# A change to a kernel

A Trainium2 kernel in raw Bass. Each change is traced through the code before it is run; then its result is given, and at the end why.

## The inputs

From the reference program:

~~~python
D_MODEL = 1024
BATCH = 1
SEQ = 512
DEPTH = 2
D_FF = 4 * D_MODEL
NORM_EPS = 1e-6
N_EVEN = (DEPTH + 1) // 2
N_ODD = DEPTH // 2
GDN_HEADS = 8
GDN_HEAD_DIM = 64
GDN_WIDTH = GDN_HEADS * GDN_HEAD_DIM
GDN_CONV = 4
GDN_CHUNK = 64
SC_WIDTH = D_MODEL - GDN_WIDTH
SC_CONV = 3
EVEN_IN = 4 * GDN_WIDTH + 2 * GDN_HEADS + 3 * SC_WIDTH
NSA_HEADS = 16
NSA_HEAD_DIM = D_MODEL // NSA_HEADS
NSA_KV_GROUPS = 4
NSA_HPG = NSA_HEADS // NSA_KV_GROUPS
NSA_KV_WIDTH = NSA_KV_GROUPS * NSA_HEAD_DIM
CMP_BLOCK = 32
CMP_STRIDE = 16
CMP_HIDDEN = 256
SEL_BLOCK = 64
N_SELECT = 16
WINDOW = 512
Q_BLOCK = 128
ODD_IN = NSA_HEADS * NSA_HEAD_DIM + 6 * NSA_KV_WIDTH + 3 * NSA_HEADS
ROPE_THETA = 500000.0
ROPE_DIM = NSA_HEAD_DIM // 4
N_HEADS = D_MODEL // 128
QK_NOPE_DIM = 64
QK_ROPE_DIM = 32
QK_HEAD_DIM = QK_NOPE_DIM + QK_ROPE_DIM
V_HEAD_DIM = 64
ATTN_WIDTH = N_HEADS * V_HEAD_DIM
Q_LORA_RANK = D_MODEL // 4
KV_LORA_RANK = D_MODEL // 4
ROPE_THETA_2 = 10000.0
N_BRANCHES = 2
def setup_inputs(seed=0):
    out = dict(first_inputs(seed))
    for name, value in second_inputs(seed + 1).items():
        if name != "x":
            out[name + "_2"] = value
    return out
def setup_inputs(seed=0):
    import zlib
    import numpy as np
    out = dict(_drawn_inputs(seed))
    spreads = {}
    factors = {'mix_norm': 4.146,
     'mlp_norm': 5.125,
     'final_norm': 5.281,
     'ev_o_norm': 8.0,
     'od_cmp_pos': 3.553,
     'norm_g_2': 4.035,
     'q_latent_g_2': 8.0,
     'kv_latent_g_2': 8.0,
     'w_uq_2': 3.502,
     'q_head_g_2': 8.0,
     'k_head_g_2': 8.0,
     'b_merge_2': 7.545}
    for name, (base, spread) in spreads.items():
        noise = np.random.default_rng([zlib.crc32(name.encode()), seed]).standard_normal(out[name].shape)
        drawn = base * np.exp(spread * noise) if base else spread * noise
        out[name] = jnp.asarray(drawn.astype(out[name].dtype))
    for name, factor in factors.items():
        out[name] = (out[name] * factor).astype(out[name].dtype)
    return out
~~~

## The kernel

This version passes the check below. Parts that the changes do not touch are left out, as marked.

~~~python
import numpy as np
from concourse import mybir
F32 = mybir.dt.float32
F32R = mybir.dt.float32r
BF16 = mybir.dt.bfloat16
ACT = mybir.ActivationFunctionType
ALU = mybir.AluOpType
AX = mybir.AxisListType.X
P = 128
T = 512
D = 1024
KT = D // P
NT = T // P
FF_PARTS = 8
RING = 3
# ... lines 16 to 20 left out
N_CMP = T // 16
# ... lines 22 to 25 left out
FK = T // 2 // P
# ... lines 27 to 42 left out
    at, out = 0, {}
# ... lines 44 to 48 left out
PHASE0, PHASE0_N = columns([("blk64", P), ("triu", P), ("notyet", P)])
PHASE1, PHASE1_N = columns([("causal", P), ("cmp_mask", NT * N_CMP), ("rot", P), ("cos", T), ("sin", T)])
PHASE2, PHASE2_N = columns([("dft_d", 2 * P), ("cos4", T), ("sin4", T), ("blk64_2", P), ("blk32_4", 4)])
# ... lines 52 to 59 left out
AB_ROWS = 40
# ... lines 61 to 75 left out
def constant_arrays():
    f4 = np.float32
    eye, i, j = np.eye(P, dtype=f4), np.arange(P)[None, :], np.arange(P)[:, None]
    common = np.concatenate([eye, np.ones((P, P), f4)], 1)
    phase0 = np.concatenate([
# ... lines 81 to 91 left out
    cos, sin, _ = rope_rows(10000.0, MLA_ROPE, 0, MLA_ROPE)
# ... lines 93 to 95 left out
    phase2 = np.concatenate([np.cos(ang) * norm, -np.sin(ang) * norm, cos, sin, (i // 64 == j // 64).astype(f4),
# ... lines 97 to 99 left out
def stream_of(inp):
    blocks = []
# ... lines 102 to 128 left out
    ab = np.zeros((D, AB_ROWS), w.dtype)
# ... lines 130 to 150 left out
    for key, half in NSA_FRONT:
# ... lines 152 to 190 left out
    def put(name, a, n=0):
        at = PARAMS[name][0] + n
        out[:a.shape[0], at:at + a.shape[1]] = a
# ... lines 194 to 252 left out
    if key[0] in ("kk1", "kk2", "qk"):
        return [(key[0], 2 * key[1] + s) for s in range(2)]
    if key[0] in ("y5", "d5"):
# ... lines 256 to 284 left out
def plan_core():
    block, bank, split, beside, early = {}, {}, {}, {}, set()
    uses, fills, turn, at = [0] * 8, [0] * 8, [0, 0], 0
# ... lines 288 to 290 left out
        take(key, b, key in early or pool == 1 and key[0] not in ("lat", "hs2", "kpe"))
    def take(key, b, announced=True):
        bank[key] = (b, uses[b], fills[b])
# ... lines 294 to 297 left out
        beside[key] = uses[b + 1]
    def gemm(keys, blocks, pool=0, apart=False):
# ... lines 300 to 302 left out
        for key in keys:
# ... lines 304 to 309 left out
        for key in keys:
# ... lines 311 to 325 left out
        key, b = ("tile", layer, part, m), at_blocks(1)
        block[key] = (b, b)
        bank[key] = (m, uses[m], fills[m])
# ... lines 329 to 362 left out
        for i, key in enumerate(keys):
# ... lines 364 to 397 left out
    for ch in range(NT):
# ... lines 399 to 419 left out
    for key, half in NSA_FRONT:
# ... lines 421 to 437 left out
        for key in keys:
# ... lines 439 to 455 left out
        for which in (1, 0):
# ... lines 457 to 489 left out
    sums = [block[key][0] + n for kind in ("up", "gate") for key in block if key[0] == kind for n in range(2)]
    return block, bank, split, beside, early, at, sums
class Core:
    pass
def place(nc, c):
    at = (nc.sbuf_base + 63) // 64 * 64
    top = nc.sbuf_usable_end
    def put(name, shape, offset, dtype=F32):
        size = (4 * int(np.prod(shape[1:])) + 31) // 32 * 32
        assert offset + size <= top, (name, offset + size - top)
        return nc.alloc_sbuf_tensor_at(name, shape, dtype, offset=offset), offset + size
    def aligned(n):
        return (n + 2048 - 1) // 2048 * 2048
    c.tiny, at = put("tiny", [P, 64], at)
# ... lines 504 to 515 stand in the diff
    at_rstd = at
# ... lines 517 to 527 stand in the diff
    c.phase2, _ = put("phase2", [P, PHASE2_N], phase)
    tail = (top - 2 * 32768) // 2048 * 2048
    h, a, local = tail, tail + 32768, at
    c.h_hi, _ = put("h_hi", [P, KT, T], h, F32R)
    c.h_lo, _ = put("h_lo", [P, KT, T], h + 16384, F32R)
    c.a_hi, _ = put("a_hi", [P, KT, T], a, F32R)
    c.a_lo, _ = put("a_lo", [P, KT, T], a + 16384, F32R)
# ... lines 535 to 543 left out
    c.qkv, o = put("qkv", [P, 12, T], local)
    c.wT, _ = put("wT", [P, 4, T], local + 4 * 2048)
    c.u, _ = put("u", [P, 4, T], local + 8 * 2048)
    c.z, o = put("z", [P, 4, T], o)
    c.Ld, _ = put("Ld", [P, GDN_H * NT, BASE], o)
    c.MT, o = put("MT", [P, 2, T], o)
    c.Ls, _ = put("Ls", [P, BASE, BASE], o)
    c.kbe, o = put("kbe", [P, NT, P], o)
    c.vtok, o = put("vtok", [P, NT, P], o)
    c.outer, _ = put("outer", [P, BASE * BASE // 4], o)
    c.Y5, o = put("Y5", [P, 8 * 32], o)
    c.Y6, o = put("Y6", [P, 8 * 64], o)
    c.inv, _ = put("inv", [P, BASE, BASE], o)
    c.invT, _ = put("invT", [P, BASE, BASE], o + 4096)
# ... lines 558 to 561 left out
    c.gc_row, _ = put("gc_row", [P, T], o)
    c.e_row, o = put("e_row", [P, T], o)
# ... lines 564 to 570 left out
    c.AT0, _ = put("AT0", [P, 4, T], a)
    c.AT1, _ = put("AT1", [P, 4, T], a + 16384)
    c.q_lo1, _ = put("q_lo1", [P, 8, T], local, F32R)
    c.q_hi1, _ = put("q_hi1", [P, 8, T], a, F32R)
    c.q, o = put("q", [P, 8, T], local)
    c.keys_lo, _ = put("keys_lo", [P, 2, 2, T], o, F32R)
# ... lines 577 to 602 left out
    c.v2, _ = put("v2", [P, NT, T], local)
    c.z_a, _ = put("z_a", [P, 4, T], o)
    c.z_f, _ = put("z_f", [P, 4, T], o + 8192)
    c.cn_hi, o = put("cn_hi", [P, 4, T], o, F32R)
    c.cn_lo, o = put("cn_lo", [P, 4, T], o, F32R)
    c.d_hi, _ = put("d_hi", [P, FK, FG, 2 * P], o, F32R)
    c.d_lo, _ = put("d_lo", [P, FK, FG, 2 * P], o + 8192, F32R)
    c.q2_r, _ = put("q2_r", [P, MLA_H, T], o, F32R)
    c.q2, o = put("q2", [P, MLA_H, T], o)
    c.k2_r, _ = put("k2_r", [P, 4, T], o, F32R)
    c.k2, o = put("k2", [P, 4, T], o)
    c.k2_pe_r, _ = put("k2_pe_r", [P, 2, T], o, F32R)
    c.k2_pe, o = put("k2_pe", [P, 2, T], o)
    c.k_hi, _ = put("k_hi", [P, 4, T], a, F32R)
    c.q_hi, _ = put("q_hi", [P, 4, T], a + 16384, F32R)
    odd = [put(f"u_odd_{i}", [P, 2, T // 2], o + 2048 * i)[0] for i in range(2)]
    o += 4096
    c.head_t, _ = put("head_t", [P, 2, T], a + 16384)
# ... lines 621 to 625 left out
    c.probT2, _ = put("probT2", [P, 2, 2, T], a + 8192)
    c.kpe, _ = put("kpe", [P, T], a + 8192 + 4096)
    c.k_root, _ = put("k_root", [P, 4, T], a)
    c.kn = [far[:, 0, :], far[:, 1, :], c.probT2[:, 0, 0, :], c.probT2[:, 0, 1, :]]
    assert o <= tail, o - tail
    place_gates(c, put, local, at_rstd, a)
    c.u_f, _ = put("u_f", [P, 4, T], a + 16384 + 8192)
def place_gates(c, put, local, at_rstd, a):
    far = local + 57344
    c.t2_hi, _ = put("t2_hi", [P, PAIRS, 4, HALF], local, F32R)
    low, o = put("t2_lo", [P, 3, 4, HALF], local + 40960, F32R)
    low_far, _ = put("t2_lo_far", [P, 1, 4, HALF], far, F32R)
# ... lines 638 to 645 left out
    at = [at_rstd, at_rstd + 2048, local + 53248, local + 55296, at_rstd + 4096, at_rstd + 6144, far + 4096]
# ... lines 647 to 653 left out
def add_semaphores(nc, ctx, c):
    def sem(name):
        return ctx.enter_context(nc.semaphore(name))
# ... lines 657 to 660 left out
    c.common_loaded = sem("common_loaded")
    c.params_loaded = sem("params_loaded")
    c.params_rest = sem("params_rest")
    c.phase0_loaded = sem("phase0_loaded")
    c.phase1_loaded = sem("phase1_loaded")
    c.phase2_loaded = sem("phase2_loaded")
# ... lines 667 to 680 left out
    c.split_hi = sem("split_hi")
    c.split_lo = sem("split_lo")
    c.vector_step = sem("vector_step")
# ... lines 684 to 689 stand in the diff
    c.rstd_ready = sem("rstd_ready")
    c.final_ready = sem("final_ready")
    c.gain_ready = sem("gain_ready")
# ... lines 693 to 697 left out
    c.g_ln_ready = sem("g_ln_ready")
# ... lines 699 to 746 left out
def prob_count(n, s, b):
    full, rest = divmod(n, len(NSA_STEPS))
    widths = [2 * len(brs) for _, brs in NSA_STEPS]
# ... lines 750 to 756 stand in the diff
        if n:
            pe.wait_ge(c.bank_read[b], n)
        return c.psum[b]
    def claim_pair(key):
        b, n, _ = bank[key]
        if n:
            pe.wait_ge(c.bank_read[b], n)
        if beside[key]:
            pe.wait_ge(c.bank_read[b + 1], beside[key])
# ... lines 766 to 769 left out
        b, n, _ = bank[key]
        pe.wait_ge(c.bank_read[b], n + 1)
    def three(out, w_hi, w_lo, x_hi, x_lo, first, last):
        mm(out, w_hi, x_lo, start=first, stop=False)
        mm(out, w_lo, x_hi, start=False, stop=False)
        return mm(out, w_hi, x_hi, start=False, stop=last)
    def gemm(key, x_hi, x_lo, tile0=0, needs=None, cols=T, view=None, beside=None, width=P):
        out = claim(key)[0:width, 0:cols]
        if view:
            out = view(out)
        for k in range(len(x_hi)):
# ... lines 781 to 790 left out
            elif key in early and k == len(x_hi) - 1:
                ins.then_inc(fill(key), 1)
            if beside:
                beside(k)
    def token_major(keys, x_hi, x_lo, n_in, needs=None, beside=None):
        outs = [claim(key) for key in keys]
        first, last = block[keys[0]]
        for k in range(n_in):
# ... lines 799 to 807 left out
                            k == 0, k == n_in - 1)
            if half:
# ... lines 810 to 815 stand in the diff
            i = sums[0]
            pe.wait_ge(c.sq_ready, i + 1)
            mm(out[0:rows, :], over, c.sq[0:rows, i % 2, :], start=k == 0, stop=k == n - 1).then_inc(c.sq_used, 1)
            sums[0] += 1
    def norm_sum(n):
        i = NORMS.index(n)
        out = claim(("ssq", n))
        read(("squares", n))
        mm(out[:, :], ones, c.norm[:, i % 2, :], start=True, stop=True).then_inc(fill(("ssq", n)), 1)
# ... lines 825 to 830 left out
    def seven(key, half, t_hi, t_lo, w_sums, free=None, ready=None):
# ... lines 832 to 835 left out
        for n, (_, w, x) in enumerate(SEVEN):
# ... lines 837 to 899 left out
    k0 = {n: c.phase0[:, a:a + w] for n, (a, w) in PHASE0.items()}
# ... lines 901 to 946 left out
        for s, ch, n in blocks_of:
# ... lines 948 to 958 left out
        for s, ch, n in blocks_of:
# ... lines 960 to 970 left out
        for s, ch, n in blocks_of:
            ins = mm(out[high, 64 * n:64 * n + 64], c.MT[low, s, ch * P + 64:ch * P + P], c.X[low, n, :], start=True, stop=True)
        ins.then_inc(fill(("y6", p)), 1)
    def inverse_128_out(p):
        out = claim(("d6", p))
        read(("y6", p))
        read(("d5", p, 1))
        for s, ch, n in blocks_of:
# ... lines 979 to 981 left out
    def solved_values(p):
        out = claim(("u", p))
        read(("d6", p))
        read(("vt", p))
        for s, ch, n in blocks_of:
            ins = mm(out[:, 64 * n:64 * n + 64], c.XT[:, s, chunks[ch]], c.vtok[:, ch, pair[s]], start=True, stop=True)
        ins.then_inc(fill(("u", p)), 1)
    def solved_keys(p):
        out = claim(("w", p))
        read(("kt", p))
        for s, ch, n in blocks_of:
            ins = mm(out[pair[s], chunks[ch]], c.kbe[:, ch, pair[s]], c.XT[:, s, chunks[ch]], start=True, stop=True)
        ins.then_inc(fill(("w", p)), 1)
    def beside_tile(t):
# ... lines 996 to 1002 stand in the diff
                    turned(key, {"kt": 4, "vt": 8}[key[0]] + key[1])
                elif key[0] == "y5":
# ... lines 1005 to 1016 left out
                    gates(key)
        return run
    for t, tile in enumerate(GDN_TILES):
# ... lines 1020 to 1027 stand in the diff
        out = c.psum[bank[("o", ch)][0]]
        for h in range(GDN_H):
            p, s = h // 2, h % 2
# ... lines 1031 to 1034 left out
    def step_state(ch):
        out = claim(("ds", ch))
# ... lines 1037 to 1046 left out
    claim(("o", 0))
# ... lines 1048 to 1050 left out
    for ch in range(1, NT):
# ... lines 1052 to 1055 left out
        out = claim(("ws", ch))
        for p in range(4):
            ins = mm(out[:, p * P:p * P + P], c.wT[:, p, t], c.S[:, p, :], start=True, stop=True)
        ins.then_inc(fill(("ws", ch)), 1)
        out = claim(("o", ch))
        if ch == 1:
# ... lines 1062 to 1075 stand in the diff
        pe.wait_ge(c.split_lo, split[("ya", NT - 1)] + 1)
    for m in range(KT):
        gemm(("out", 0, m), a_hi[0:4], a_lo[0:4], tile0=4 * (m % 2), needs=solved if m == 0 else None)
# ... lines 1079 to 1081 left out
    def block_hidden(key, half):
        n, kv, b = 5 * N_CMP, key[1], block[key][half]
        out = c.psum[bank[key][0]] if half else claim(key)
# ... lines 1085 to 1098 left out
    for key, half in NSA_FRONT:
# ... lines 1100 to 1215 left out
    k2 = {n: c.phase2[:, a:a + w] for n, (a, w) in PHASE2.items()}
    for l in range(LAYERS2):
        for name, n in (("ckv", 2), ("cq", 2), ("kpe", 1), ("uf", 4)):
            for i in range(n):
                gemm((name, l, i), h_hi, h_lo, needs=parted("h", 4 + l) if name == "ckv" and i == 0 else None)
                if name == "ckv" and i == 0:
                    norm_sum(5 if l else "final")
                if l == 0 and name == "cq" and i == 1:
# ... lines 1224 to 1230 stand in the diff
        mm(out[:, :], ones[rope_rows_in, :], c.sq[rope_rows_in, sums[0] % 2, :], start=True, stop=True).then_inc(c.sq_used, 1)
        sums[0] += 1
        cn_hi, cn_lo = tiles(c.cn_hi, 4), tiles(c.cn_lo, 4)
        for i in range(4):
# ... lines 1235 to 1244 stand in the diff
                q_sums.append(claim(("hs2", l, "q"))[:, 0:NT * MLA_H].rearrange("p (n h) -> p n h", n=NT))
# ... lines 1246 to 1252 stand in the diff
                ins.then_inc(c.sq_used, 1)
                sums[0] += 1
        b = block[("v2", l, 0)][0]
        pe.wait_ge(c.w_lo_ready, b + 1)
        for tt in range(NT):
            out, t = claim(("v2", l, tt)), slice(tt * P, tt * P + P)
# ... lines 1259 to 1264 left out
        def scores(quad):
# ... lines 1266 to 1270 left out
            for i in range(2):
                outs.append(claim_pair(keys[i]))
# ... lines 1273 to 1340 left out
        for k in range(FK):
            pe.wait_ge(c.w_lo_ready, first + k + 1)
            slot, last = (first + k) % RING, k == FK - 1
# ... lines 1344 to 1378 left out
    key = {1: ("out", 0, k), 2: ("down", 0, FF_PARTS - 1, k), 3: ("out", 1, k), "final": ("down", 1, FF_PARTS - 1, k),
           5: ("out2", 0, k)}[n]
    b, use, _ = bank[key]
# ... lines 1382 to 1388 left out
    return row.rearrange("p (h c) -> p h c", h=8)
def block_positions(pa):
# ... lines 1391 to 1397 stand in the diff
    eps = pa["eps"]
    count = {"w": 0, "w21": 0, "s_hi": 0, "sq": 0, "used": 0, "rstd": 0, "step": 0, "norm_sq": 0}
    reader = [None, None]
    def weights(upto):
        while count["w"] <= min(upto, n_blocks - 1):
            b = count["w"]
# ... lines 1404 to 1407 left out
            if b in sums:
# ... lines 1409 to 1411 left out
            if b in sums:
                end = 4 * SUM_BLOCK if sums.index(b) % 2 else 3 * SUM_BLOCK
                cols, to = slice(SUM_BLOCK, end), slice(SUM_BLOCK - PAIR_SHIFT, end - PAIR_SHIFT)
                ins = f(c.w_hi[:, b % RING, to], c.raw[:, b % RING, cols], ACT.Copy)
                cols = slice(end, n)
            if cols.start < n:
                ins = f(c.w_hi[:, b % RING, cols], c.raw[:, b % RING, cols], ACT.Copy)
            ins.then_inc(c.w_hi_ready, 1)
            count["w"] += 1
    def w21(b):
# ... lines 1422 to 1428 left out
        if i < UP_SUMS and i % (UP_SUMS // 2) == 0:
            for n in SUM_BANKS:
                act.wait_ge(c.bank_read[n], beside[("mlp", i // (UP_SUMS // 2), n)])
        elif i >= UP_SUMS and (i - UP_SUMS) % (2 * len(GATE_PAIRS)) == 0:
            act.wait_ge(c.split_lo, split[("t2", (i - UP_SUMS) // (2 * len(GATE_PAIRS)), PAIRS - 1)] + 1)
        f(c.psum[SUM_BANKS[0]][:, 0:SUM_BLOCK], c.raw[:, b % RING, 0:SUM_BLOCK], ACT.Copy).then_inc(c.w21_ready, 1)
    def sums_hi(b):
# ... lines 1436 to 1440 left out
        if i > 1:
            act.wait_ge(c.block_used, sums[i - 2] + 1)
        f(sum_slots(c, i)[0][:, i % 2, :], c.pairs[SUM_BANKS[0] // 2][:, :, :].rearrange("p b t -> p (b t)"), ACT.Copy).then_inc(c.s_hi_ready, 1)
    def product(key):
        weights(block[key][1] + 2)
        if key in early:
# ... lines 1447 to 1450 left out
        b, _, n = bank[key]
# ... lines 1452 to 1454 left out
        b, n, _ = bank[key]
# ... lines 1456 to 1458 left out
    def step(ins):
        ins.then_inc(c.scalar_step, 1)
        count["step"] += 1
        act.wait_ge(c.scalar_step, count["step"])
    def square_buffer(i, sem, value):
        if reader[i % 2]:
            act.wait_ge(*reader[i % 2])
        reader[i % 2] = (sem, value)
        return c.sq[:, i % 2, :]
# ... lines 1468 to 1473 stand in the diff
        act.wait_ge(c.sq_used, count["used"])
        f(dst, c.psum[bank[key][0]][0:rows, :], ACT.Ln, bias=eps[0:rows, :], scale=1.0 / width).then_inc(release(key), 1)
    def rstds(keys, width, n=1):
        outs = [c.rstd[:, (count["rstd"] + i) % 2, :] for i in range(len(keys))]
        for key, out in zip(keys, outs):
            log_mean(out, key, width, n)
        for key, out in zip(keys, outs):
            read(key)
            f(out, out, ACT.Exp, scale=-0.5).then_inc(c.rstd_ready, 1)
        count["rstd"] += len(keys)
    def hi(key, dst, after=None):
        if after:
            read(after)
        elif key in source:
            act.wait_ge(c.split_src, source[key] + 1)
        f(dst, c.stage[:, split[key] % 3, :], ACT.Copy).then_inc(c.split_hi, 1)
    def norm_square(n, k):
# ... lines 1491 to 1503 left out
        f(dst[:, :], c.x[:, k, :], ACT.Square).then_inc(c.norm_sq, 1)
    def norm_hi(n, k):
        f(c.h_hi[:, k, :], c.x[:, k, :], ACT.Copy, scale=norm_gain(c, pa, n, k)).then_inc(c.split_hi, 1)
# ... lines 1507 to 1511 left out
    def norm_root(n):
        out = c.norm[:, NORMS.index(n) % 2, :]
        f(out, filled(("ssq", n))[:, :], ACT.Ln, bias=eps, scale=1.0 / D).then_inc(release(("ssq", n)), 1)
# ... lines 1515 to 1526 left out
    def mlp(layer):
        norm_n = 2 * layer + 1
        tile, first_pair = [block[("tile", layer, *key)][0] for key in FIRST_TILES], block[("up", layer, *UP_PAIRS[0])][0]
        def gained(i):
            if i:
                act.wait_ge(c.split_lo, split[("t", norm_n, i - 1)] + 1)
            else:
                for b in INPUT_BANKS:
                    act.wait_ge(c.bank_read[b], beside[("mlp", layer, b)])
            f(c.psum[INPUT_BANKS[0]][:, :], c.x[:, 2 * i, :], ACT.Copy, scale=norm_gain(c, pa, norm_n, 2 * i)).then_inc(c.gained, 1)
        def input_sums_hi(i):
            act.wait_ge(c.t_ready, layer * PAIRS + i + 1)
            f(c.t_hi[:, i, :, :].rearrange("p b t -> p (b t)"),
              c.pairs[INPUT_BANKS[0] // 2][:, :, :].rearrange("p b t -> p (b t)"), ACT.Copy).then_inc(c.split_hi, 1)
        def squared(part, m, b):
# ... lines 1542 to 1544 left out
            f(y[:, :], y[:, :], ACT.Square).then_inc(c.split_hi, 1)
# ... lines 1546 to 1572 left out
        for n, (part, g) in enumerate(UP_PAIRS):
# ... lines 1574 to 1581 left out
            f(c.first[:, n % 2, :], filled((*key, 0))[:, 0:HALF], ACT.Copy).then_inc(c.first_ready, 1)
# ... lines 1583 to 1593 left out
    ab = slice(0, AB_ROWS)
    f(c.tiny[ab, 0:1], pa["a_log"][ab, :], ACT.Exp)
# ... lines 1596 to 1600 left out
    weights(1)
    for k in range(KT):
        if k == 3:
# ... lines 1604 to 1615 stand in the diff
            count["used"] += 1
            act.wait_ge(c.sq_used, count["used"])
            ins = f(out, out, ACT.Ln, bias=eps, scale=1.0)
        step(ins)
        for out in outs:
# ... lines 1621 to 1627 stand in the diff
                if key[0] == "gcr":
                    read(key)
                    act.dma_start(c.row_dram[0:GDN_H, :], c.gc_row[0:GDN_H, :]).then_inc(c.row_saved, 16)
                elif key[0] == "vt":
                    f(c.vtok[:, :, :].rearrange("p n d -> p (n d)"), filled(key)[:, :], ACT.Copy).then_inc(release(key), 1)
                elif key[0] == "y5":
                    for a in range(2):
                        odd, part = slice(64 * a + 32, 64 * a + 64), (*key, a)
                        f(c.Y5[odd, :], filled(part)[odd, 0:256], ACT.Copy, scale=-1.0).then_inc(release(part), 1)
                elif key[0] == "d5":
                    part = (*key, 1)
                    f(c.XT[64:96, :, :].rearrange("p s (n e) -> p (s n) e", n=NT)[:, :, 96:128],
                      filled(part)[64:96, 0:256].rearrange("p (n e) -> p n e", n=8), ACT.Copy).then_inc(release(part), 1)
                elif key[0] == "y6":
                    f(c.Y6[64:P, :], filled(key)[64:P, :], ACT.Copy, scale=-1.0).then_inc(release(key), 1)
                elif key[0] == "w":
                    f(c.wT[:, key[1], :], filled(key)[:, :], ACT.Copy).then_inc(release(key), 1)
# ... lines 1645 to 1671 left out
    for t, tile in enumerate(GDN_TILES):
# ... lines 1673 to 1676 left out
        for n in SILU_AT.get(t, ()):
            act.wait_ge(c.conv_ready, n + 1)
            key = GDN_TILES[n]
            f(c.qkv[:, key[1], :], c.psum[bank[key][0]][:, :], ACT.Silu).then_inc(release(key), 1)
# ... lines 1681 to 1727 left out
    def step_hi(ch):
        key, cols = ("ya", ch), slice(ch * P, ch * P + P)
        read(("o", ch))
        f(c.a_hi[:, 0:4, cols], c.stage[:, split[key] % 3, :].rearrange("p (a i) -> p a i", a=4), ACT.Copy).then_inc(c.split_hi, 1)
# ... lines 1732 to 1737 left out
    for ch in range(1, NT):
# ... lines 1739 to 1755 left out
    for kv in range(2):
        f(by_phase(c.kc_hi[:, kv, 4, :])[:, :, 0:2], block_positions(pa), ACT.Copy).then_inc(c.kc_hi_ready, 1)
# ... lines 1758 to 1770 left out
        key, rows = rope_tiles[i]
# ... lines 1772 to 1778 left out
    def score_hi(kind, n):
        act.wait_ge(c.rope_out[2 if kind == "keys" else n // 2], 16 * 4)
        src, dst = [nsa_part(t, n) for t in ((c.keys, c.keys_hi) if kind == "keys" else (c.q, c.q_hi1))]
        f(dst, src, ACT.Copy).then_inc(c.score_hi, 1)
    for kv in range(2):
        for m in range(2):
# ... lines 1785 to 1787 left out
            dst, src = c.hid_k[:, m, :], out[:, 0:P]
            if kv:
                dst = c.hid_v[:, m, :].rearrange("p (g n c) -> p g n c", g=4, n=4)
                src = src.rearrange("p (g c) -> p g c", g=4).unsqueeze(2).to_broadcast([P, 4, 4, N_CMP])
            f(dst, src, ACT.Silu, bias=c.tiny[:, 8 + i:9 + i]).then_inc(release(key), 1)
# ... lines 1793 to 1795 left out
    key = ("kcb",)
    act.wait_ge(c.kcb_clear, 1)
    for s in range(2):
        rows = slice(64 * s, 64 * s + 64)
        src = filled(key)[rows, 0:P].rearrange("p (n s c) -> p n s c", s=2, c=N_CMP)[:, :, s]
# ... lines 1801 to 1803 left out
    f(c.vcb[:, :, :].rearrange("p g d -> p (g d)"), filled(("vcb",))[:, 0:4 * NSA_D], ACT.Copy).then_inc(release(("vcb",)), 1)
# ... lines 1805 to 1808 left out
        key = ("pcT", qt)
# ... lines 1810 to 1841 left out
    for tt in (2, 3):
        f(c.v[:, tt, :], c.psum[bank[("v", tt)][0]][:, :], ACT.Copy, scale=c.tiny[:, 20 + tt:21 + tt]).then_inc(release(("v", tt)), 1)
    for i in range(len(NSA_ITEMS) + 3):
        if 2 <= i < len(NSA_ITEMS) + 2:
# ... lines 1846 to 1848 left out
            f(c.probT[:, n % 4, :, 0:end], c.pairs[bank[key][0] // 2][:, :, 0:end], ACT.Copy).then_inc(release(key), 1)
# ... lines 1850 to 1860 left out
        if i >= 4 and (i - 4) % len(NSA_STEPS) == NSA_LAST:
            j = (i - 4) // len(NSA_STEPS)
            act.wait_ge(c.attn_out, j + 1)
            f(c.a_hi[:, j, :], c.psum[bank[("o1", j)][0]][:, :], ACT.Copy).then_inc(c.attn_hi, 1)
    act.wait_ge(c.attn_out, 8)
    f(c.a_hi[:, 7, :], c.psum[bank[("o1", 7)][0]][:, :], ACT.Copy).then_inc(c.attn_hi, 1)
    act.dma_start(c.phase2[:, :], c.in_phase2).then_inc(c.phase2_loaded, 16)
# ... lines 1868 to 1870 left out
    for l in range(LAYERS2):
# ... lines 1872 to 1883 left out
            passed("cq", l, i)
        passed("kpe", l, 0)
# ... lines 1886 to 1892 stand in the diff
        i, rope_part = count["sq"], slice(MLA_NOPE, MLA_QK)
        f(square_buffer(i, c.sq_used, i + 1)[rope_part, :], c.kpe[rope_part, :], ACT.Square).then_inc(c.sq_ready, 1)
        count["sq"] += 1
        passed("uf", l, 3)
# ... lines 1897 to 1908 stand in the diff
        count["used"] += 5
        for i in range(4):
            act.wait_ge(c.k_sum_ready, l * 4 + i + 1)
            key = ("hs2", l, "k", i)
            f(c.k_root[:, i, :], c.psum[bank[key][0]][:, :], ACT.Ln, bias=eps, scale=1.0 / MLA_QK).then_inc(release(key), 1)
        def value_out(tt):
            key = ("v2", l, tt)
            f(c.v2[:, tt, :], (filled if key in early else product)(key)[:, :], ACT.Copy).then_inc(release(key), 1)
# ... lines 1917 to 1919 left out
        for i in range(4):
            read(("hs2", l, "k", i))
# ... lines 1922 to 1924 left out
        def key_hi(i):
            act.wait_ge(c.heads_full, 6 * l + 3 + i)
            f(c.k_hi[:, i, :], c.k2[:, i, :], ACT.Copy).then_inc(c.heads_hi, 1)
            if i % 2:
                f(rope_keys_hi(c, l)[i // 2], c.k2_pe[:, i // 2, :], ACT.Copy).then_inc(c.heads_hi, 1)
        for i in range(2):
            act.wait_ge(c.heads_full, 6 * l + 1 + i)
            f(c.q2_r[:, 2 + i, :], c.q2[:, i, :], ACT.Copy).then_inc(c.heads_hi, 1)
        for i in range(4, MLA_H):
            read(("uq", l, i - 2))
            square(c.q2[:, i, :])
            f(c.q_hi[:, i - 4, :], c.q2[:, i, :], ACT.Copy).then_inc(c.heads_hi, 1)
# ... lines 1937 to 1940 left out
        key, q_root = ("hs2", l, "q"), c.q_root[:, :, :].rearrange("p n h -> p (n h)")
        count["used"] += 6
        act.wait_ge(c.sq_used, count["used"])
        f(q_root, c.psum[bank[key][0]][:, 0:NT * MLA_H], ACT.Ln, bias=pa["eps_qk"]).then_inc(release(key), 1)
# ... lines 1945 to 1959 left out
        def turned_back(n):
# ... lines 1961 to 1965 left out
            f(c.probT2[:, n % 2, 1, :], out[:, 1, :], ACT.Copy).then_inc(release(key), 1)
# ... lines 1967 to 1985 left out
        for k in range(FK):
            for g in range(FG):
                f(c.d_hi[:, k, g, :], filled(("dd", l, g, k))[:, 0:2 * P], ACT.Copy).then_inc(c.d_hi_ready, 1)
        def inputs(i):
            banks = GATE_INPUT_BANKS[i]
            if i < 2:
                for b in banks:
                    act.wait_ge(c.bank_read[b], beside[("gates", l, b)])
            else:
                act.wait_ge(c.split_lo, split[("t2", l, i - 2)] + 1)
            f(c.psum[banks[1]][:, HALF:T], c.h_hi[:, 2 * i, HALF:T].bitcast(F32), ACT.Copy).then_inc(c.gained, 1)
        def inputs_hi(i):
            act.wait_ge(c.t_ready, 2 * PAIRS + l * PAIRS + i + 1)
            f(c.t2_hi[:, i, :, :].rearrange("p b t -> p (b t)"),
              c.pairs[GATE_INPUT_BANKS[i][0] // 2][:, :, :].rearrange("p b t -> p (b t)"), ACT.Copy).then_inc(c.split_hi, 1)
        def gate(branch, m):
            at, sig = (l * 2 + branch) * KT + m, c.stage[:, m % 2, :] if branch else c.gated[m]
            f(sig, sig, ACT.Sigmoid, bias=pa["merge"][:, at:at + 1]).then_inc(c.sig_ready, 1)
        def merged_hi(m):
            act.wait_ge(c.merged, l * KT + m + 1)
            f(c.m_hi[m], c.psum[bank[("y", l, 1, m)][0]][:, :], ACT.Copy).then_inc(c.split_hi, 1)
# ... lines 2007 to 2036 left out
        for n, (branch, p) in enumerate(GATE_PAIRS):
# ... lines 2038 to 2048 left out
            f(c.first_g[:, n % 2, :], filled((*key, 0))[:, 0:HALF], ACT.Copy).then_inc(c.first_ready, 1)
# ... lines 2050 to 2065 left out
def program_vector(dve, nc, c, block, bank, split, early, sums):
# ... lines 2067 to 2070 left out
    ident = c.common[:, 0:P]
    count = {"step": 0, "rstd": 0, "norm_sq": 0, "norm_sum": 0}
    def product(key):
        if key in early:
# ... lines 2075 to 2078 left out
        b, _, n = bank[key]
# ... lines 2080 to 2082 left out
        b, n, _ = bank[key]
# ... lines 2084 to 2086 left out
    def step(ins):
        ins.then_inc(c.vector_step, 1)
        count["step"] += 1
        dve.wait_ge(c.vector_step, count["step"])
# ... lines 2091 to 2094 left out
    def stage(key, writes=True):
# ... lines 2096 to 2142 left out
    def weight_sums(b):
        i, slot = sums.index(b), b % RING
# ... lines 2145 to 2260 left out
    ab = slice(0, AB_ROWS)
    x_row, e_row = c.ab_row[ab, :], c.e_row[ab, :]
    key = ("ab",)
# ... lines 2264 to 2270 left out
        key, u = ("qkv", i), c.sc[:, n % 2, :]
# ... lines 2272 to 2360 left out
        key, y = ("l2", i), c.qkv[:, i, :]
# ... lines 2362 to 2391 left out
        if tile[0] == "qkv":
# ... lines 2393 to 2425 left out
        o, key = c.psum[bank[("o", ch)][0]], ("ya", ch)
# ... lines 2427 to 2432 left out
        key, cols = ("ya", ch), slice(ch * P, ch * P + P)
# ... lines 2434 to 2437 left out
    for ch in range(NT):
# ... lines 2439 to 2474 left out
    key = ("gl_gates",)
# ... lines 2476 to 2498 left out
    for key, half in NSA_FRONT:
# ... lines 2500 to 2537 left out
        key, b, y = ("rope", i), 2 * (i % 2), c.rope_x[:, i, :]
# ... lines 2539 to 2558 left out
    for i, (kind, n) in enumerate(NSA_PARTS):
        dve.wait_ge(c.score_hi, i + 1)
        src, hi_part, lo_part = [nsa_part(t, n) for t in ((c.keys, c.keys_hi, c.keys_lo) if kind == "keys" else (c.q, c.q_hi1, c.q_lo1))]
# ... lines 2562 to 2602 left out
    k2 = {n: c.phase2[:, a:a + w] for n, (a, w) in PHASE2.items()}
    for l in range(LAYERS2):
# ... lines 2605 to 2612 left out
        pe_rows, swapped, key, k_gain = slice(MLA_NOPE, MLA_QK), slice(MLA_QK, P), ("kpe", l, 0), pa["k_head"][:, l:l + 1]
# ... lines 2614 to 2648 left out
        rope_sum, key = c.norm[:, 1 - NORMS.index(4 + l) % 2, :], ("hs2", l, "rope")
# ... lines 2650 to 2757 left out
        def gate_rooted(branch, m, key, out=None):
# ... lines 2759 to 2770 left out
        def merged_lo(m):
            dve.wait_ge(c.split_hi, split[("m", l, m)] + 1)
            tt_op(c.m_lo[m], c.psum[bank[("y", l, 1, m)][0]][:, :], c.m_hi[m].bitcast(F32), ALU.subtract).then_inc(c.split_lo, 1)
# ... lines 2774 to 2835 left out
def build(nc, in_x, in_weights, in_common, in_phase0, in_phase1, in_phase2, in_params, out):
    from contextlib import ExitStack
    block, bank, split, beside, early, n_blocks, sums = plan_core()
    assert in_weights.shape[0] == n_blocks, (in_weights.shape, n_blocks)
    ctx = ExitStack()
    with ctx:
# ... lines 2842 to 2850 left out
        blocks = ctx.enter_context(nc.Block())
        @blocks.sync
        def _(sp):
            for i in range(KT // 2):
                if i == 1:
                    sp.dma_start(c.raw[:, 0, 0:TILES * AB_ROWS], in_weights[0][:, 0:TILES * AB_ROWS]).then_inc(c.raw_loaded[0], 16)
                sp.dma_start(c.x[:, 2 * i:2 * i + 2, :], in_x[2 * i * P:2 * (i + 1) * P, :].rearrange("(k p) t -> p k t", p=P))\
                    .then_inc(c.x_loaded[i], 16)
            for b in range(1, RING):
                sp.dma_start(c.raw[:, b, :], in_weights[b]).then_inc(c.raw_loaded[b], 16)
            sp.dma_start(c.common[:, :], c.in_common).then_inc(c.common_loaded, 16)
            sp.dma_start(c.params[:, PARAMS_FIRST:], c.in_params[:, PARAMS_FIRST:]).then_inc(c.params_rest, 16)
            sp.dma_start(c.phase0[:, :], c.in_phase0).then_inc(c.phase0_loaded, 16)
            for b in range(RING, n_blocks):
                sp.wait_ge(c.w_lo_ready, b - RING + 1)
                sp.dma_start(c.raw[:, b % RING, :], in_weights[b]).then_inc(c.raw_loaded[b % RING], 16)
            for m in range(KT):
                bnk, use, _ = bank[("out2", LAYERS2 - 1, m)]
# ... lines 2869 to 2881 stand in the diff
                    end = 4 * SUM_BLOCK if sums.index(b) % 2 else 3 * SUM_BLOCK
                    ins = low_part(b % RING, SUM_BLOCK, end, PAIR_SHIFT)
# ... lines 2884 to 2892 stand in the diff
        @blocks.tensor
        def _(pe):
            program_tensor(pe, nc, c, block, bank, split, beside, early, sums)
def kernel(**inputs):
# ... lines 2897 to 2899 left out
    common, phase0, phase1, phase2 = constant_arrays()
    arrays = {
        "in_x": np.ascontiguousarray(inp["x"][0].T), "in_weights": stream_of(inp), "in_common": common, "in_phase0": phase0,
        "in_phase1": phase1, "in_phase2": phase2, "in_params": parameter_array(inp),
# ... lines 2904 to 2910 left out
~~~

## The check

Each version is built for the chip and then run in the instruction-level simulator with its race detector on. The run must end, and the outputs must be finite and agree with the reference within bounds. A version can fail by a data race, a semaphore race, a deadlock, NaN or inf, wrong values, a read of memory that it has not written, or a refusal by the build. The simulator fills memory that was never written with NaN and refuses most reads of bytes that still belong to an earlier tile. The race detector takes semaphore waits and drains, with what follows from them, as order. Queue order serves between TensorE's matmuls and transposes, except in the row-tile case below; on another engine it does not order a compute instruction's write after an earlier compute instruction's read, whatever the distance. It also counts as data races, when nothing orders them, two engines on one PSUM bank and 32-partition quadrant, reads included; two matmuls from different row tiles of one tiling mode into one bank and quadrant; and two Pool instructions in which different Q7 cores both read or both write the same 16 partitions, the cores being counted from each operand's start partition. A wait on an engine's compute instruction covers its earlier compute instructions. Most reads of SBUF or PSUM bytes last written under another tensor's name are refused, padding included.

## Change 1, to the kernel above

~~~diff
--- before.py
+++ after.py
@@ -504,12 +504,14 @@
     c.q_root, at = put("q_root", [P, NT, MLA_H], at)
     c.nb2, at = put("nb2", [P, 3, 8], at)
     c.egl, at = put("egl", [P, NT, 4], at)
+    c.ones_r, _ = put("ones_r", [P, P], at + 4 * P, F32R)
     c.common, at = put("common", [P, COMMON_N], at)
     at = aligned(at)
     c.x, at = put("x", [P, KT, T], at)
     c.raw, at = put("raw", [P, RING, TILES * P], at)
     c.w_hi, at = put("w_hi", [P, RING, TILES * P], at, F32R)
     c.w_lo, at = put("w_lo", [P, RING, TILES * P], at, F32R)
+    c_stage = at
     c.stage, at = put("stage", [P, 3, T], at)
     c.norm_r, _ = put("norm_r", [P, 2, T], at, F32R)
     c.norm, at = put("norm", [P, 2, T], at)
@@ -517,11 +519,15 @@
     c.XT, _ = put("XT", [P, 2, T], at)
     c.rope_x, _ = put("rope_x", [P, 3, T], at)
     c.rstd, at = put("rstd", [P, 2, T], at)
+    c.sq_hi, _ = put("sq_hi", [P, 2, T], c_stage, F32R)
+    c.sq_lo, _ = put("sq_lo", [P, 2, T], at, F32R)
     c.sq, at = put("sq", [P, 2, T], at)
     c.params, at = put("params", [P, PARAMS_N], at)
     at = (at + 63) // 64 * 64
     phase = at
     at = aligned(at + 4 * max(PHASE_N, PHASE0_N + 2 * T))
+    c.blk64_r, _ = put("blk64_r", [P, P], phase + 4 * PHASE0["blk64"][0], F32R)
+    c.blk64_2_r, _ = put("blk64_2_r", [P, P], phase + 4 * PHASE2["blk64_2"][0], F32R)
     c.phase0, _ = put("phase0", [P, PHASE0_N], phase)
     c.eg, _ = put("eg", [P, 2, T], phase + 4 * PHASE0_N)
     c.phase1, _ = put("phase1", [P, PHASE1_N], phase)
@@ -684,6 +690,8 @@
     c.scalar_step = sem("scalar_step")
     c.sq_ready = sem("sq_ready")
     c.sq_used = sem("sq_used")
+    c.sq_lo_ready = sem("sq_lo_ready")
+    c.masks_rounded = sem("masks_rounded")
     c.norm_sq = sem("norm_sq")
     c.norm_sum = sem("norm_sum")
     c.norm_ready = sem("norm_ready")
@@ -750,7 +758,7 @@
     return full * sum(widths) + sum(widths[:rest]) + s * len(NSA_ITEMS[n][2]) + b + 1
 def program_tensor(pe, nc, c, block, bank, split, beside, early, sum_blocks):
     mm = nc.tensor.matmul
-    ident, ones = c.common[:, 0:P], c.common[:, P:2 * P]
+    ident, ones = c.common[:, 0:P], c.ones_r[:, :].bitcast(F32)
     sums = [0]
     def claim(key):
         b, n, _ = bank[key]
@@ -810,6 +818,16 @@
                 ins.then_inc(c.block_used, 1)
             if beside:
                 beside(k)
+    rounded_sums = [0]
+    def sum_rounded(key, over, n=1):
+        out = claim(key)
+        for k in range(n):
+            slot = sums[0] % 2
+            pe.wait_ge(c.sq_lo_ready, rounded_sums[0] + 1)
+            mm(out[:, :], over, c.sq_hi[:, slot, :], start=k == 0, stop=False)
+            mm(out[:, :], over, c.sq_lo[:, slot, :], start=False, stop=k == n - 1).then_inc(c.sq_used, 1)
+            sums[0] += 1
+            rounded_sums[0] += 1
     def sum_squares(key, over, n=1, rows=P):
         out = claim(key)
         for k in range(n):
@@ -996,7 +1014,7 @@
         def run(k):
             for key in BESIDE.get((t, k), ()):
                 if key[0] == "l2":
-                    sum_squares(key, k0["blk64"])
+                    sum_rounded(key, c.blk64_r[:, :])
                 elif key[0] in ("kk1", "kk2", "qk"):
                     grams(*key)
                 elif key[0] in ("kt", "vt"):
@@ -1020,8 +1038,10 @@
         gemm(tile, h_hi, h_lo, beside=beside_tile(t))
         if t == 0:
             pe.wait_ge(c.common_loaded, 16)
+            pe.wait_ge(c.masks_rounded, 1)
             norm_sum(0)
             pe.wait_ge(c.phase0_loaded, 16)
+            pe.wait_ge(c.masks_rounded, 2)
     def short_half(m):
         gemm(("outb", m), a_hi[4:8], a_lo[4:8], tile0=4 * (m % 2), needs=parted("yb") if m == 0 else None)
     def step_out(ch):
@@ -1062,14 +1082,14 @@
             pe.wait_ge(c.q_decayed, 4)
         for p in range(4):
             mm(out[:, p * P:p * P + P], c.S[:, p, :], c.qkv[:, p, t], start=p == 0, stop=False, skip_group_check=True)
-        sum_squares(("on", ch - 1), k0["blk64"])
+        sum_squares(("on", ch - 1), c.blk64_r[:, :].bitcast(F32))
         short_half(ch)
         read(("ws", ch))
         if ch < NT - 1:
             step_state(ch)
         step_out(ch)
     short_half(NT)
-    sum_squares(("on", NT - 1), k0["blk64"])
+    sum_squares(("on", NT - 1), c.blk64_r[:, :].bitcast(F32))
     for m in range(NT + 1, KT):
         short_half(m)
     def solved(k):
@@ -1224,7 +1244,7 @@
                     norm_sum(4)
                 if name == "uf" and i == 1:
                     for which in (1, 0):
-                        sum_squares(("lat", l, which), ones, 2)
+                        sum_rounded(("lat", l, which), c.ones_r[:, :], 2)
         rope_rows_in = slice(MLA_NOPE, MLA_QK)
         out = claim(("hs2", l, "rope"))
         pe.wait_ge(c.sq_ready, sums[0] + 1)
@@ -1235,10 +1255,11 @@
             gemm(("kn", l, i), cn_hi[2:4], cn_lo[2:4], tile0=2 * i, needs=parted("cn", l, first=2) if i == 0 else None)
         if l == 0:
             pe.wait_ge(c.phase2_loaded, 16)
+            pe.wait_ge(c.masks_rounded, 3)
         for h in range(6):
             gemm(("uq", l, h), cn_hi[0:2], cn_lo[0:2], tile0=2 * h if h < 4 else 2 * h - 4, needs=parted("cn", l) if h == 0 else None)
             if 2 <= h < 6:
-                sum_squares(("hs2", l, "k", h - 2), k2["blk64_2"])
+                sum_rounded(("hs2", l, "k", h - 2), c.blk64_2_r[:, :])
         q_sums = []
         def query_sums(first, last):
             if not q_sums:
@@ -1246,7 +1267,7 @@
             for i in range(first, last):
                 at = sums[0]
                 pe.wait_ge(c.sq_ready, at + 1)
-                over, h0, n = (k2["blk32_4"], 4 * i, 4) if i < 2 else (k2["blk64_2"][:, 0:P:64], 2 * (i - 2), 2)
+                over, h0, n = (k2["blk32_4"], 4 * i, 4) if i < 2 else (c.blk64_2_r[:, 0:P:64].bitcast(F32), 2 * (i - 2), 2)
                 for qt in range(NT):
                     ins = mm(q_sums[0][:, qt, h0:h0 + n], c.sq[:, at % 2, qt * P:qt * P + P], over, start=i == qt == 0, stop=i == 5 and qt == NT - 1,
                              skip_group_check=True)
@@ -1391,7 +1412,7 @@
     return pa["cmp_pos"].rearrange("p (c h) -> p h c", c=2)
 def source_numbers(split):
     return {key: n for n, key in enumerate(k for k in split if k[0] == "cn")}
-def program_scalar(act, nc, c, block, bank, split, beside, early, n_blocks, sums):
+def program_scalar(act, nc, c, block, bank, split, beside, early, n_blocks, sums, squares_behind):
     f = nc.scalar.activation
     source = source_numbers(split)
     pa = {n: c.params[:, a:a + w] for n, (a, w) in PARAMS.items()}
@@ -1468,6 +1489,12 @@
     def square(src, rows=P):
         i = count["sq"]
         f(square_buffer(i, c.sq_used, i + 1)[0:rows, :], src, ACT.Square).then_inc(c.sq_ready, 1)
+        count["sq"] += 1
+    def square_parts(src):
+        i = count["sq"]
+        f(square_buffer(i, c.sq_used, i + 1), src, ACT.Square)
+        f(c.sq_hi[:, i % 2, :], src, ACT.Square).then_inc(c.sq_ready, 1)
+        squares_behind.append((count["w"], i))
         count["sq"] += 1
     def log_mean(dst, key, width, n=1, rows=P):
         count["used"] += n
@@ -1604,12 +1631,16 @@
             weights(2)
         norm_square(0, k)
     weights(3)
+    act.wait_ge(c.common_loaded, 16)
+    f(c.ones_r[:, :], c.common[:, P:2 * P], ACT.Copy).then_inc(c.masks_rounded, 1)
+    act.wait_ge(c.phase0_loaded, 16)
+    f(c.blk64_r[:, :], c.phase0[:, PHASE0["blk64"][0]:PHASE0["blk64"][0] + P], ACT.Copy).then_inc(c.masks_rounded, 1)
     norm_root(0)
     act.wait_ge(c.params_rest, 16)
     weights(4)
     act.wait_ge(c.g_e_ready, 1)
     step(f(c.e_row[ab, :], c.e_row[ab, :], ACT.Exp, scale=-1.0))
-    f(c.e_row[ab, :], c.e_row[ab, :], ACT.Ln, bias=c.common[ab, P:P + 1]).then_inc(c.g_ln_ready, 1)
+    f(c.e_row[ab, :], c.e_row[ab, :], ACT.Ln, bias=c.ones_r[ab, 0:1].bitcast(F32)).then_inc(c.g_ln_ready, 1)
     def head_roots(*tiles):
         outs = [c.psum[bank[("l2", i)][0]][:, :] for i in tiles]
         for out in outs:
@@ -1621,7 +1652,7 @@
             f(out, out, ACT.Exp, scale=-0.5).then_inc(c.l2_root, 1)
     def head_square(i):
         read(("qkv", i))
-        square(c.qkv[:, i, :])
+        square_parts(c.qkv[:, i, :])
     def beside_tile(t):
         for k in range(KT):
             for key in BESIDE.get((t, k), ()):
@@ -1886,7 +1917,7 @@
         passed("uf", l, 1)
         for i in LATENTS:
             read((("cq", "ckv")[i // 2], l, i % 2))
-            square(c.c[:, i, :])
+            square_parts(c.c[:, i, :])
         passed("uf", l, 2)
         rstds([("lat", l, 1), ("lat", l, 0)], 2 * P, 2)
         act.wait_ge(c.kpe_ready, l + 1)
@@ -1897,12 +1928,15 @@
         for i in LATENTS:
             hi(("cn", l, i), c.cn_hi[:, i, :])
         passed("kn", l, 3)
+        if l == 0:
+            act.wait_ge(c.phase2_loaded, 16)
+            f(c.blk64_2_r[:, :], c.phase2[:, PHASE2["blk64_2"][0]:PHASE2["blk64_2"][0] + P], ACT.Copy).then_inc(c.masks_rounded, 1)
         for i in range(6):
             key = ("uq", l, i)
             f(c.q2[:, i if i < 2 else i + 2, :], product(key)[:, :], ACT.Copy).then_inc(release(key), 1)
             if 1 <= i < 5:
                 read(("kn", l, i - 1))
-                square(c.kn[i - 1])
+                square_parts(c.kn[i - 1])
         for i in range(2):
             read(("uq", l, i))
             square(c.q2[:, i, :])
@@ -2869,13 +2903,24 @@
                 sp.wait_ge(c.bank_read[bnk], use + 1)
                 sp.dma_start(out[m * P:m * P + P, :], c.x[:, m, :]).then_inc(c.out_written, 16)
             sp.wait_ge(c.out_written, 16 * KT)
+        squares_behind = []
+        @blocks.scalar
+        def _(act):
+            program_scalar(act, nc, c, block, bank, split, beside, early, n_blocks, sums, squares_behind)
         @blocks.gpsimd
         def _(pool):
             def low_part(slot, first, end, shift):
                 to = slice(first - shift, end - shift)
                 return nc.gpsimd.tensor_tensor(c.w_lo[:, slot, to], c.raw[:, slot, first:end],
                                                c.w_hi[:, slot, to].bitcast(F32), ALU.subtract)
+            def square_low(i):
+                pool.wait_ge(c.sq_ready, i + 1)
+                nc.gpsimd.tensor_tensor(c.sq_lo[:, i % 2, :], c.sq[:, i % 2, :], c.sq_hi[:, i % 2, :].bitcast(F32), ALU.subtract)\
+                    .then_inc(c.sq_lo_ready, 1)
             for b in range(n_blocks):
+                for behind, i in squares_behind:
+                    if behind == b:
+                        square_low(i)
                 pool.wait_ge(c.w_hi_ready, b + 1)
                 n, end = TILES * (P if b else AB_ROWS), 0
                 if b in sums:
@@ -2884,9 +2929,6 @@
                 if end < n:
                     ins = low_part(b % RING, end, n, 0)
                 ins.then_inc(c.w_lo_ready, 1)
-        @blocks.scalar
-        def _(act):
-            program_scalar(act, nc, c, block, bank, split, beside, early, n_blocks, sums)
         @blocks.vector
         def _(dve):
             program_vector(dve, nc, c, block, bank, split, early, sums)
~~~

### Trace

1. The diff in order.
- Placement: `ones_r` (F32R, 512 B per partition) over columns 128 to 255 of `common`. `sq_hi` (4096 B) from `c_stage`, the start of `stage` (6144 B), so it covers stage slots 0 and 1. `sq_lo` on exactly the bytes of `sq`. `blk64_r` and `blk64_2_r` inside the phase area. `at` does not grow.
- Semaphores `sq_lo_ready` and `masks_rounded` added.
- TensorE: `ones` reads `ones_r` bitcast to F32. New `sum_rounded` (two F32R matmuls per square) for `l2`, `lat` and `hs2 k`. Waits on `masks_rounded` for 1, 2 and 3. The `on` and query sums read the rounded masks as F32.
- ScalarE: `square_parts` (two squares, one increment, one entry in `squares_behind`); three mask copies; the `e_row` bias moved to `ones_r`.
- GpSimd: `square_low`, run between weight blocks. The scalar body is moved ahead of the gpsimd body.

2. Is `ones_r` written before its readers, and does anything still read those bytes as `common`? ScalarE waits `common_loaded` for 16 and then copies `c.common[:, P:2 * P]` onto the same bytes, element for element, incrementing `masks_rounded` to 1. TensorE waits for 1 before `norm_sum(0)`, and every printed use of the name `ones` comes through the bitcast. The bias, formerly `c.common[ab, P:P + 1]`, is now `c.ones_r[ab, 0:1]`. `ident` stays in columns 0 to 127. A use of the old columns in an omitted line cannot be seen.

3. ScalarE reads its own `ones_r` write as that bias; is a completion wait between them? The preceding `step(f(c.e_row...Exp...))` increments `scalar_step` and waits for its own count. That instruction is later than the mask copy, and the wait covers earlier ScalarE instructions.

4. Masks 2 and 3. `blk64_r` is copied after `phase0_loaded`; TensorE waits for 2 before any later tile's `l2` sum. `blk64_2_r` is copied only at l = 0, after `phase2_loaded`, and TensorE waits for 3 before the `uq` gemms that carry the `hs2 k` sums. At l = 1 the bytes still stand under that name. The query sums' second operand was moved to `c.blk64_2_r[:, 0:P:64].bitcast(F32)`, while `blk32_4` is other columns still under `phase2`. No printed reader is left under the old names.

5. Can the new mask waits close a cycle at the start? ScalarE reaches the copies after `weights(3)`, which already stood there. It then waits for DMAs that sync issues before its first wait, `sp.wait_ge(c.w_lo_ready, ...)`: `common`, `params`, `phase0` in that order. TensorE stops for mask 1 after gemm 0, and the `ssq` root follows the mask copies on ScalarE. The mask copies need nothing from `norm_sum(0)`, so this ends. For mask 3, the phase 2 DMA was issued on ScalarE's own queue much earlier.

6. One square by hand, i = 0. ScalarE writes `sq[:, 0]`, then `sq_hi[:, 0]`, and increments `sq_ready` on the second. The wait for 1 on GpSimd covers both. GpSimd computes `sq_lo[:, 0] = sq - sq_hi` in place over `sq` and raises `sq_lo_ready` to 1. TensorE waits for `rounded_sums[0] + 1` = 1, reads hi and lo, and the second matmul raises `sq_used`. For i = 2, `square_buffer` waits `sq_used` for 1, so the rewrite of slot 0 follows the GpSimd read and write and both matmuls. There is one `sq_used` increment per square as before, so `count["used"]`, including `+= 5` (one rope plus four k sums), still fits.

7. Mixed sums: does `sums[0] % 2` stay with `count["sq"] % 2`? Both kinds of square raise `count["sq"]` once, and both kinds of sum raise `sums[0]` once. `rounded_sums` counts only the rounded ones, matching `sq_lo_ready`. A plain square after a rounded one rewrites `sq` under its own name before TensorE reads it. The rope square writes rows 64 to 95 and its matmul reads only those rows.

8. Does GpSimd's new order deadlock? An entry holds `count["w"]` = w at the time ScalarE issues the square, so w_hi blocks 0 to w - 1 precede it on ScalarE. GpSimd does the low parts 0 to w - 1, then the square, then block w. Example: w = 5 puts it after block 4 and before block 5. ScalarE produces w_hi 5 only after that square, so GpSimd's order equals ScalarE's and adds no backward edge. Several entries with one w go in list order. At the end, the last rounded squares are the l = 1 `uq` ones; gates and `out2` weights follow, so w stays below `n_blocks` and the loop reaches them.

9. `squares_behind` must be filled before GpSimd's body is traced. The diff places `@blocks.scalar` first, which serves if bodies run as they are decorated. The printed code does not settle whether tracing could be deferred; nothing shown says that it is.

10. Operands. GpSimd touches only SBUF here, all starting at partition 0, so each core keeps its own 16 partitions. The two inputs have the same pattern as the existing `low_part`. Both matmul operands are F32R tensors written by ScalarE or GpSimd in that type. The output is [128, 512] fp32, one 2 KiB bank, and the `start` flag appears only at k = 0 on the hi matmul. The Trainium skill's PSUM page says the first matmul of a group clears the written bits and the rest accumulate, so for `lat` with n = 2 the four matmuls sum properly.

11. The aliasing with `stage`. At `lat`, can VectorE stage `cn` while TensorE still reads `sq_hi`? `rstds` runs both `log_mean` calls, each waiting `sq_used`, before any Exp raises `rstd_ready`. Staging `cn` needs that normalizer, so all `sq_hi` reads are over. The staging wait itself is in omitted lines.

12. At `hs2 k`, are the `cn` stage reads over when `sq_hi` is rewritten? The first `square_parts(c.kn[0])` comes after `product(("uq", l, 1))`, whose matmuls follow `parted("cn", l)`; that requires the low parts, hence the VectorE stage reads and the ScalarE `hi` copies before them. At l = 1 the earlier sigmoid use of slots `m % 2` precedes the normalized h that feeds the latents. Later sigmoids follow ScalarE's `sq_used` wait for the k sums.

13. At `l2`, does a `yb` value get staged between the head squares? The `on` sums, which overlap `ya` and `yb` traffic, keep plain `sum_squares` and never touch `sq_hi`. `BESIDE`, `GDN_TILES` and VectorE's staging lines are omitted, so the order of the first `yb` staging against the last `l2` sum cannot be fixed here.

14. Numerically, `sq_hi + sq_lo` keeps the square to nearly fp32, and the masks are zeros and ones, presumably exact after rounding for `ones` and `blk64`. The blocks of `blk64_2` come from `astype(f4)` of a comparison, also exact. No value drift is expected.

15. Weighing: no printed line yields a failure. The riskiest new access is `sq_hi` on stage slots 0 and 1, closed at `lat` by `act.wait_ge(c.sq_used, count["used"])` ahead of the Exp, and open only for the unseen `l2` schedule, where a data race would be met. A pass is the forecast.

Verdict before the run: it passes the check (chance of passing: 74 in 100).

### Result

The version passed the check. It also gave the right result on a Trainium2 chip.

## Why change 1 passed

A near version read memory that it had not written, or went out of bounds:

~~~text
RuntimeError: Attempt to read data for sbuf tensor common_54 (id: 11) accessed memory that's potentially conflicting with
  - ones_r_53 (line 500, 
~~~

From that version to this one:

~~~diff
--- before.py
+++ after.py
@@ -759,5 +759,5 @@
 def program_tensor(pe, nc, c, block, bank, split, beside, early, sum_blocks):
     mm = nc.tensor.matmul
-    ident, ones = c.common[:, 0:P], c.common[:, P:2 * P]
+    ident, ones = c.common[:, 0:P], c.ones_r[:, :].bitcast(F32)
     sums = [0]
     def claim(key):
@@ -1083,5 +1083,5 @@
         for p in range(4):
             mm(out[:, p * P:p * P + P], c.S[:, p, :], c.qkv[:, p, t], start=p == 0, stop=False, skip_group_check=True)
-        sum_squares(("on", ch - 1), k0["blk64"])
+        sum_squares(("on", ch - 1), c.blk64_r[:, :].bitcast(F32))
         short_half(ch)
         read(("ws", ch))
@@ -1090,5 +1090,5 @@
         step_out(ch)
     short_half(NT)
-    sum_squares(("on", NT - 1), k0["blk64"])
+    sum_squares(("on", NT - 1), c.blk64_r[:, :].bitcast(F32))
     for m in range(NT + 1, KT):
         short_half(m)
@@ -1268,5 +1268,5 @@
                 at = sums[0]
                 pe.wait_ge(c.sq_ready, at + 1)
-                over, h0, n = (k2["blk32_4"], 4 * i, 4) if i < 2 else (k2["blk64_2"][:, 0:P:64], 2 * (i - 2), 2)
+                over, h0, n = (k2["blk32_4"], 4 * i, 4) if i < 2 else (c.blk64_2_r[:, 0:P:64].bitcast(F32), 2 * (i - 2), 2)
                 for qt in range(NT):
                     ins = mm(q_sums[0][:, qt, h0:h0 + n], c.sq[:, at % 2, qt * P:qt * P + P], over, start=i == qt == 0, stop=i == 5 and qt == NT - 1,
@@ -1641,5 +1641,5 @@
     act.wait_ge(c.g_e_ready, 1)
     step(f(c.e_row[ab, :], c.e_row[ab, :], ACT.Exp, scale=-1.0))
-    f(c.e_row[ab, :], c.e_row[ab, :], ACT.Ln, bias=c.common[ab, P:P + 1]).then_inc(c.g_ln_ready, 1)
+    f(c.e_row[ab, :], c.e_row[ab, :], ACT.Ln, bias=c.ones_r[ab, 0:1].bitcast(F32)).then_inc(c.g_ln_ready, 1)
     def head_roots(*tiles):
         outs = [c.psum[bank[("l2", i)][0]][:, :] for i in tiles]
~~~

The change could most easily break on ownership of bytes. `ones_r` sits at `at + 4 * P`, which is columns 128 to 255 of `common`. ScalarE's copy, `f(c.ones_r[:, :], c.common[:, P:2 * P], ACT.Copy)`, hands those 512 bytes per partition to a new name. From then on a read of those columns through `common` is refused, even though the ones are still there.

Two lines keep this right. `ident, ones = c.common[:, 0:P], c.ones_r[:, :].bitcast(F32)` moves the TensorE reader, and `bias=c.ones_r[ab, 0:1].bitcast(F32)` moves the ScalarE one. `ident` may stay, since columns 0 to 127 are never renamed. `pe.wait_ge(c.masks_rounded, 1)` before `norm_sum(0)` puts the write first.

The near version kept `c.common[:, P:2 * P]` and `bias=c.common[ab, P:P + 1]`, and it still read `k0["blk64"]` in the `on` sums and `k2["blk64_2"]` in the query sums, over the bytes of the other two masks. Its message reports a read of `common_54` conflicting with `ones_r_53`. It does not name the reading instruction: likely `norm_sum(0)`, which already stands behind the copy, with the bias read failing alike.

The deciding rule is the check's: most reads of bytes last written under another tensor's name are refused. The message shows it applied. What the near version would do on a chip is not run.

The trace in hindsight. The forecast was right. 

Step 2 decided it: it went through both readers of the renamed columns, the TensorE name `ones` and the `e_row` bias, and found each moved to `ones_r`. Step 3 added the wait between the copy and the bias read, and step 4 found the readers of the other two masks moved.

Steps 9, 11 and 13 rested partly on what is not printed: when the bodies are traced, the staging wait for `cn`, and the `l2` staging order. The pass settles that `squares_behind` was filled in time and that the detector found no race on `sq_hi` over `stage` in this schedule. Step 15 left the `l2` order of step 13 as the only open point of that access; no fault came from it.

To carry over. When a rounded copy is placed over part of an existing tensor under a new name, list every later reader of those bytes on every engine, bias operands included, up to the next write of the bytes under another name, and check that each uses the new name after the copy.
